# A change to a kernel

A Trainium2 kernel in raw Bass. Each change is traced through the code before it is run; then its result is given, and at the end why.

## The inputs

From the reference program:

~~~python
D_MODEL = 1024
BATCH = 1
SEQ = 512
DEPTH = 2
D_MLSTM = D_MODEL
N_MLSTM_HEADS = 4
MLSTM_HEAD_DIM = D_MLSTM // N_MLSTM_HEADS
D_CONV = D_MODEL
N_CONV_GROUPS = 8
D_MIX = D_MLSTM + D_CONV
D_IN_PROJ = 2 * D_MLSTM + 2 * D_CONV
MLSTM_CONV_K = 4
CONFORMER_CONV_K = 31
CHUNK = 128
D_FF = 4 * D_MODEL
N_ADA = 6
EPS = 1e-6
DEPTH_2 = 1
GRID_W = 64
CTX_LEN = 256
CONV_W = 1024
CONV_K = 3
N_HEADS = 16
HEAD_DIM = 64
ATTN_W = N_HEADS * HEAD_DIM
WIN_ROWS_MAX = 8
WIN_COLS = 16
ROPE_BASE = 10000.0
N_BRANCH = 2
IN_SIZES = [CONV_W] * 4 + [ATTN_W] * 4 + [D_MODEL] * N_BRANCH
IN_COLS = sum(IN_SIZES)
K_OFF = 4 * CONV_W + ATTN_W
V_END = 4 * CONV_W + 3 * ATTN_W
_drawn_inputs = setup_inputs
def setup_inputs(seed=0):
    out = dict(first_inputs(seed))
    for name, value in second_inputs(seed + 1).items():
        if name != "x":
            out[name + "_2"] = value
    return out
def setup_inputs(seed=0):
    import zlib
    import numpy as np
    out = dict(_drawn_inputs(seed))
    spreads = {}
    factors = {'b_conv_m': 4.333,
     'g_mh': 3.238,
     'b_dw': 3.922,
     'b_cn': 7.292,
     'conv_b_2': 8.0,
     'rpb_2': 8.0}
    for name, (base, spread) in spreads.items():
        noise = np.random.default_rng([zlib.crc32(name.encode()), seed]).standard_normal(out[name].shape)
        drawn = base * np.exp(spread * noise) if base else spread * noise
        out[name] = __import__('jax').numpy.asarray(drawn.astype(out[name].dtype))
    for name, factor in factors.items():
        out[name] = (out[name] * factor).astype(out[name].dtype)
    return out
~~~

## The kernel

This version passes the check below. Parts that the changes do not touch are left out, as marked.

~~~python
from collections import deque
from contextlib import ExitStack
import numpy as np
import concourse.bass as bass
from concourse import mybir
F32 = mybir.dt.float32
BF16 = mybir.dt.bfloat16
F32R = mybir.dt.float32r
ALU = mybir.AluOpType
ACT = mybir.ActivationFunctionType
AX = mybir.AxisListType
P = 128
D = 1024
T = 512
DT = D // P
DEPTH = 2
HEADS, HEAD_D = 4, 256
# ... lines 18 to 22 left out
GRID = 64
ROWS = T // GRID
CTX = 256
A_HEADS, A_DIM = 16, 64
WIN = 16
CH_COLS = P // ROWS
N_CH = T // P
K_COLS = 32
K_START = [0, 8, 24, 32]
TOEP = 48
# ... lines 33 to 38 stand in the diff
MLP_ORDER = ("up0", "up1", "down0", "up2", "down1", "up3", "down2", "down3")
# ... lines 40 to 47 left out
    def __init__(self, sem, step=1):
        self.sem, self.step = sem, step
        self.count, self.place = 0, {}
    def mark(self, *key):
        self.count += self.step
        assert self.place.setdefault(key, self.count) == self.count, key
        return self.sem
    def at(self, *key):
        return self.sem, self.place.get(key, 0)
    def latest(self):
        return self.sem, self.count
# ... lines 59 to 61 left out
    def wait_ge(self, sem, value):
        if isinstance(self.e, Dry):
            return
        assert value > 0, sem.name
        if self.seen.get(sem.name, 0) < value:
            self.seen[sem.name] = value
            self.engine.wait_ge(sem, value)
def block(key, src, is_split):
    src = src.rearrange("(k p) n -> p k n", p=P)
# ... lines 71 to 73 left out
    def gemm_blocks(key, w, row0, kt, col0, groups, between=(), first=0, skip=0):
# ... lines 75 to 110 left out
        for step in MLP_ORDER:
# ... lines 112 to 117 left out
    for key, col in (("q2", 4096), ("k2", 5120), ("v2", 6144), ("g_b", 9216), ("z_b", 7168)):
# ... lines 119 to 121 left out
        for key, col in (("z_a", 3072), ("b_gate", 0), ("c_gate", 1024), ("x_in", 2048)):
# ... lines 123 to 136 left out
        for step in (range(2, 6) if h == 0 else range(1, 6) if h == 1 else range(6)):
# ... lines 138 to 143 left out
        for step in range(3):
# ... lines 145 to 151 left out
        for kh in range(4):
# ... lines 153 to 162 left out
    while any(running) or any(waiting for _, _, waiting in queues):
# ... lines 164 to 174 left out
def build(nc, A, out):
    ctx = ExitStack()
    with ctx:
        signals = []
        def signal(name, step=1):
# ... lines 180 to 184 left out
        def at(name, slot, shape, dtype=F32, part=0):
            return nc.alloc_sbuf_tensor_at(name, shape, dtype, offset=base + int(slot * SLOT) + 4 * part)
# ... lines 187 to 195 left out
        par2 = at("params_second", 34, [P, 128])
        cols = at("columns", 34, [P, 384], part=128)
        ident = at("ident", 103, [P, P])
        ones = at("ones", 103, [P, P], part=128)
        misc = at("misc", 103, [P, 64], part=256)
# ... lines 201 to 207 stand in the diff
            return cols[:, width[0] - n:width[0]]
        mod = [column(48) for _ in range(DEPTH)]
# ... lines 210 to 234 left out
        qkv = {(s, h, m): at(f"{'qkv'[s]}{h}{m}", q_slot(h, m) + 4 * s, [P, T])
# ... lines 236 to 238 left out
        wg = at("w_gates_sb", 59, [P, 6, 32], part=256)
        a_hi = [at(f"a_hi{i}", 51, [P, T], F32R, part=(CONV_G + 1 + T) * i) for i in range(DT)]
        a_lo = [at(f"a_lo{i}", 24 + i, [P, T], F32R) for i in range(DT)]
# ... lines 242 to 248 stand in the diff
        v_t2 = [at(f"v_t{i}", 47 + 2 * i, [P, N_CH, HEAD_D]) for i in range(2)]
        pt2 = [[at(f"p_t{i}{j}", (96, 66)[i], [P, T - P * j], part=sum(T - P * n for n in range(j)))
                for j in range(N_CH)] for i in range(2)]
# ... lines 252 to 259 left out
        q2 = [at(f"q2_{i}", 59 + i, [P, T]) for i in range(DT)]
        k2 = [at(f"k2_{i}", 67 + i, [P, T]) for i in range(DT)]
        vw = at("v_windows", 75, [P, 2 * N_CH, D])
        kc = at("k_ctx", 91, [P, DT, CTX])
        vc = at("v_ctx", 95, [P, 2, D])
# ... lines 265 to 275 left out
        rot = at("rotation", 103, [P, P], part=320)
# ... lines 277 to 284 stand in the diff
        sz = [at(f"silu_za{i}", 91 + i, [P, T]) for i in range(4)]
# ... lines 286 to 296 left out
        mask_landed, out_landed = signal("mask_landed", 16), signal("out_landed", 16)
        toep_landed = [signal(f"toeplitz_landed{i}", 16) for i in range(2)]
        w_landed = [signal(f"w_landed{i}", 16) for i in range(RAW)]
        raw_free = [ctx.enter_context(nc.semaphore(f"raw_free{i}")) for i in range(RAW)]
        full = signal("bank_full")
        consts, rot_ready = signal("constants"), signal("rotation_ready")
        params_ready, cact_ready = signal("params_ready"), signal("cact_ready")
        x_even, x_odd, x_new = signal("x_even"), signal("x_odd"), signal("x_new")
        block_read, w_hi_ready = signal("block_read"), signal("w_hi_ready")
# ... lines 306 to 316 left out
        gates_ready, lf_act, row_step, rows_ready = (signal(n) for n in ("gates_ready", "forget_log", "row_step",
                                                                         "rows_ready"))
# ... lines 319 to 335 left out
        bias_ready, top_step, p_max, p_e, p_norm, p_turned = (signal(n) for n in ("bias_ready", "top_step", "p_max",
                                                                                  "p_exp2", "p_norm", "p_turned"))
        p_read, attn_read, attn_out = signal("p_read"), signal("p_turned_read"), signal("attn_out")
        gb_copied, zb_silu, zb_mul, zo_hi_ready, zo_ready = (signal(n) for n in ("g_b", "zb_silu", "zb_gated",
                                                                                 "zo_hi", "zo_ready"))
# ... lines 341 to 347 left out
        G_PRE_MIX, G_POST_MIX, G_PRE_MLP, G_POST_MLP, B_CONV_M, G_MH, B_DW, G_CN, B_CN = \
# ... lines 349 to 351 left out
        piece_no, n_pieces, slot_of, n_split = {}, 0, {}, 0
        for key, pieces, is_split in plan:
# ... lines 354 to 359 left out
        read_by = {}
# ... lines 361 to 363 left out
            def take(self, key, drained):
                while self.turn % 8 in self.open.values():
                    self.turn += 1
                i = self.turn % 8
                self.turn += 1
                if self.ends[i] is not None:
                    before, which = self.ends[i]
                    pe.wait_ge(*before.at(*which))
                self.ends[i], self.open[key], self.of[key] = drained, i, psum[i]
                return psum[i]
            def release(self, key):
                del self.open[key]
            def close(self, key):
                self.release(key)
                return full.mark(*key)
        class Feed:
            def __init__(self, make):
                self.make, self.next, self.ready, self.pieces = make, 0, set(), 0
            def step(self):
                key, pieces, is_split = plan[self.next]
                for n, piece in enumerate(pieces):
                    self.make(key, n, piece, is_split, self.pieces)
                    self.pieces += 1
                if is_split:
                    self.ready.add(key)
                self.next += 1
# ... lines 390 to 392 left out
            def need(self, key):
                while key not in self.ready:
                    self.step()
# ... lines 396 to 401 stand in the diff
        class Gemv:
# ... lines 403 to 411 left out
            def end(self, key, n):
# ... lines 413 to 440 left out
        banks = Banks()
# ... lines 442 to 456 left out
        def tensor_program():
# ... lines 458 to 498 left out
            def block_ready(key):
                for n in range(len(plan_pieces[key])):
                    p = piece_no[key] + n
                    pe.wait_ge(raw_free[p % RAW], p // RAW + 1)
            plan_pieces = {key: pieces for key, pieces, _ in plan}
            def three(ps, t, c0, hi, lo, first, last):
                pe.e.matmul(ps, w_lo[t][:, c0:c0 + P], hi, start=first, stop=False, skip_group_check=True)
                pe.e.matmul(ps, w_hi[t][:, c0:c0 + P], lo, start=False, stop=False, skip_group_check=True)
                return pe.e.matmul(ps, w_hi[t][:, c0:c0 + P], hi, start=False, stop=last, skip_group_check=True)
            def gemm_steps(key, group, kt, rhs, bank, drained, ctx_rhs=None, ctx_bank=None, ctx_drained=None):
                tiles = [4 * group + m for m in range(4)]
                ps = [banks.take(bank(n), drained(n)) for n in tiles]
                pairs = [2 * group + u for u in range(2)]
                ps2 = [banks.take(ctx_bank(u), ctx_drained(u)) for u in pairs] if ctx_rhs else []
                n_kh = kt // 4
                for kh in range(n_kh):
                    blk = (key, group, kh)
                    feed.need(blk)
                    t = slot_of[blk]
                    block_ready(blk)
                    last_kh = kh == n_kh - 1
                    for m in range(4):
                        for k in range(4):
                            yield
                            hi, lo, ready = rhs(4 * kh + k)
                            pe.wait_ge(*ready)
                            mm = three(ps[m][:, :], t, 512 * k + P * m, hi, lo, kh == 0 and k == 0, last_kh and k == 3)
                        if last_kh:
                            read_by[blk] = full, bank(tiles[m])
                            mm.then_inc(full.mark(*bank(tiles[m])), 1)
                        elif m == 3 and not ctx_rhs:
                            read_by[blk] = block_read, blk
                            mm.then_inc(block_read.mark(*blk), 1)
                        if ctx_rhs:
                            part = ps2[m // 2][:, (m % 2) * CTX:(m % 2 + 1) * CTX]
                            for k in range(4):
                                hi, lo, ready = ctx_rhs(4 * kh + k)
                                pe.wait_ge(*ready)
                                mm = three(part, t, 512 * k + P * m, hi, lo, kh == 0 and k == 0 and m % 2 == 0,
                                           last_kh and k == 3)
                            if last_kh and m % 2:
                                read_by[blk] = full, ctx_bank(pairs[m // 2])
                                mm.then_inc(full.mark(*ctx_bank(pairs[m // 2])), 1)
                            elif m == 3:
                                read_by[blk] = block_read, blk
                                mm.then_inc(block_read.mark(*blk), 1)
                        if m == 3:
                            gemv.sum_all()
                        if last_kh and m:
                            banks.release(bank(tiles[m - 1]))
                banks.release(bank(tiles[3]))
                for u in pairs if ctx_rhs else ():
                    banks.release(ctx_bank(u))
# ... lines 552 to 655 left out
            def layer(l):
# ... lines 657 to 666 left out
                for half in range(2):
# ... lines 668 to 671 left out
                    for hd in (2 * half, 2 * half + 1):
# ... lines 673 to 676 left out
                        for s in (2, 0, 1):
                            for m in range(2):
                                bank = ("qkv", l, s, hd, m)
                                ps = banks.take(bank, (qkv_act if m else qkv_dve, (l, s, hd, m)))
                                for k in range(2):
                                    j = 2 * (hd % 2) + k
                                    hi, lo = (xm if s == 2 else xc)[j]
                                    pe.wait_ge(*(xm_lo_ready if s == 2 else xc_ready).at(l, 4 * half + j))
                                    mm = three(ps[:, :], t, 512 * s + 256 * k + P * m, hi[:, :], lo[:, :], k == 0,
                                               k == 1)
                                read_by[blk] = full, bank
                                mm.then_inc(banks.close(bank), 1)
                bank = ("gates", l)
                ps = banks.take(bank, (gates_ready, (l,)))
                pe.wait_ge(*wg_landed.at(l))
                for s in range(3):
# ... lines 693 to 708 stand in the diff
                pe.wait_ge(*row_step.at(l, "c"))
                for j in range(N_CH):
                    m = pe.e.transpose(ps[:, 4 * j:4 * j + 4], row_c[:, j * P:(j + 1) * P], ident[0:4, 0:4])
                m.then_inc(banks.close(("c_col", l)), 1)
# ... lines 713 to 736 left out
                for step in MLP_ORDER:
                    q = int(step[-1])
                    for g in range(2):
                        if step[:2] == "up":
                            gemm(f"{step}_{l}", g, DT, h, lambda n: ("up", l, q, n), lambda n: (up_relu, (l, q, n)))
                        else:
                            gemm(f"{step}_{l}", g, DT, lambda k: (f1[q % 2][k][0][:, :], f1[q % 2][k][1][:, :],
                                                                  f_ready.at(l, q, k)),
# ... lines 745 to 784 stand in the diff
                h = h_tile("second")
# ... lines 786 to 797 left out
                    return gemm_steps("q2", g, DT, h, lambda n: ("q2", n), lambda n: (rope_raw, ("q2", n)))
                def hc(k):
                    return hc_hi[k][:, :], hc_lo[k][:, :], hc_ready.at(k)
                rotated("q2", 0, q_steps(0))
# ... lines 802 to 814 left out
                rotated("q2", 1, q_steps(1))
                for g in range(2):
                    rotated("k2", g, gemm_steps(
                        "k2", g, DT, h, lambda n: ("k2", n), lambda n: (rope_raw, ("k2", n)), hc,
                        lambda u: ("kc", u), lambda u: (kc_ready, (u,))))
# ... lines 820 to 837 left out
                for g in range(2):
# ... lines 839 to 845 left out
# ... lines 846 to 863 stand in the diff
# ... lines 864 to 867 left out
                for half in range(2):
                    for key, drained in (("z_a", za_silu), ("b_gate", za_gated), ("c_gate", cg_ready),
# ... lines 870 to 896 left out
            for j in range(N_CH):
                for half in range(2):
                    ps = banks.take(("out", j, half), ((out_dve, out_act)[half], (j,)))
                    for f in range(4):
                        n = 4 * half + f
                        pe.wait_ge(*x_new.at("second", n))
# ... lines 903 to 909 stand in the diff
                if is_split:
                    t = slot_of[key]
# ... lines 912 to 1057 left out
            def layer(l):
# ... lines 1059 to 1126 left out
                for half in range(2):
                    gemm(f"x_m{l}{half}", 0, DT, lambda n: x_m(4 * half + n), lambda: silu_xc(1))
                    gemm(f"z{l}{half}", 0, DT, lambda n: z(4 * half + n), beside_z)
                    for hd in (2 * half, 2 * half + 1):
                        feed.need((f"qkv{l}", hd, 0))
                        for s in (2, 0, 1):
                            act.wait_ge(*full.at("qkv", l, s, hd, 1))
                            act.e.activation(qkv[s, hd, 1][:, :], banks.of["qkv", l, s, hd, 1][:, :],
                                             ACT.Copy).then_inc(qkv_act.mark(l, s, hd, 1), 1)
                        taps.run(2)
# ... lines 1137 to 1143 stand in the diff
                feed.prefetch()
# ... lines 1145 to 1211 left out
                for step in MLP_ORDER:
                    q = int(step[-1])
                    for g in range(2):
# ... lines 1215 to 1233 stand in the diff
                act.wait_ge(*x_new.at("mlp1", DT - 1))
# ... lines 1235 to 1274 left out
                def v_evac(n):
# ... lines 1276 to 1282 left out
                    if n % 2:
# ... lines 1284 to 1287 left out
                        act.e.activation(vc_f[u % 2][:, :], banks.of["vc", u][:, :], ACT.Copy).then_inc(
                            vc_copied.mark(u), 1)
                for g in range(2):
                    gemm("v2", g, DT, v_evac)
# ... lines 1292 to 1325 stand in the diff
                    act.wait_ge(*zb_mul.at(n))
                    act.e.activation(zo[n][0][:, :], sg[r][:, :], ACT.Copy).then_inc(zo_hi_ready.mark(n), 1)
# ... lines 1328 to 1393 left out
            for j in range(N_CH):
                act.wait_ge(*full.at("out", j, 1))
                act.wait_ge(*full.at("w_o", DT - 1))
# ... lines 1397 to 1404 stand in the diff
                acc = gemv_acc[a][:, :]
# ... lines 1406 to 1418 left out
            def add(name, a, g, dst):
# ... lines 1420 to 1565 left out
            def layer(l):
# ... lines 1567 to 1633 left out
                            dve.e.tensor_copy(qkv[s, hd, 0][:, :], banks.of["qkv", l, s, hd, 0][:, :]).then_inc(
                                qkv_dve.mark(l, s, hd, 0), 1)
# ... lines 1636 to 1645 left out
                dve.e.tensor_scalar(row_lf[:, :], ps_f[0:4, :], 0.0, None, ALU.min).then_inc(row_step.mark(l, "min"), 1)
                dve.wait_ge(*row_step.latest())
                dve.e.tensor_tensor(row_lf[:, :], row_lf[:, :], row_t[:, :], ALU.subtract).then_inc(
                    row_step.mark(l, "lf"), 1)
                dve.wait_ge(*row_step.latest())
# ... lines 1651 to 1657 stand in the diff
                    row_step.mark(l, "m"), 1)
                dve.wait_ge(*row_step.latest())
                dve.e.tensor_scalar(row_negm[:, :], row_t[:, :], -1.0, None, ALU.mult).then_inc(
                    rows_ready.mark(l, "negm"), 1)
                dve.e.tensor_tensor(row_em[:, :], row_b[:, :], row_t[:, :], ALU.add).then_inc(row_step.mark(l, "em"), 1)
# ... lines 1663 to 1703 left out
                for step in MLP_ORDER:
                    q = int(step[-1])
                    for g in range(2):
                        gemm(f"{step}_{l}", g, DT,
# ... lines 1708 to 1748 stand in the diff
                scale_columns(s_2c, par2[:, 24:32], mod2c[:, 8:16], "ctx")
                feed.prefetch()
# ... lines 1751 to 1802 left out
                for g in range(2):
                    gemm("v2", g, DT, v_out)
                    for u in (2 * g, 2 * g + 1):
                        dve.wait_ge(*full.at("vc_t", u))
# ... lines 1807 to 1816 stand in the diff
                    if 0 <= n - 1 < len(work):
                        attention_normalise(n - 1)
                    if 0 <= n - 3 < len(work):
                        attention_out(n - 3)
# ... lines 1821 to 1827 stand in the diff
                    dve.e.tensor_tensor(zo[n][1][:, :], sg[r][:, :], zo[n][0][:, :].bitcast(F32),
                                        ALU.subtract).then_inc(zo_ready.mark(n), 1)
# ... lines 1830 to 1924 left out
        def pool_program():
# ... lines 1926 to 2028 left out
            def second():
# ... lines 2030 to 2040 left out
                def rope_times(key):
                    def evac(n):
# ... lines 2043 to 2045 left out
                        pool.e.tensor_tensor(t, t, rope[:, 0, :], ALU.mult).then_inc(rope_cos.mark(key, n), 1)
                    return evac
                for key in ("q2", "k2"):
                    for g in range(2):
# ... lines 2050 to 2083 stand in the diff
                    for g in range(2):
# ... lines 2085 to 2093 left out
            pool.e.memset(ones[:, :], 1.0).then_inc(consts.mark("ones"), 1)
            pool.e.memset(ident[:, :], 0.0).then_inc(consts.mark("zero"), 1)
            pool.e.memset(eps_col, EPS).then_inc(consts.mark("eps"), 1)
            pool.e.memset(one_col, 1.0).then_inc(consts.mark("one"), 1)
            pool.e.memset(ones_bf[:, :], 1.0).then_inc(consts.mark("ones_bf"), 1)
# ... lines 2099 to 2104 stand in the diff
            for l in range(DEPTH):
                layer(l)
            second()
        def sync_program():
# ... lines 2109 to 2128 left out
            def load_toeplitz(hd):
                r = hd % 2
                if hd >= 2:
                    sp.wait_ge(*bias_ready.at(hd - 2, 2))
                t = A["rpb_padded"]
                for qr in range(ROWS):
                    src = bass.AP(t.tensor, (hd * (2 * ROWS - 1) + qr) * RPB_W, [[1, CH_COLS], [RPB_W, ROWS], [1, TOEP]])
                    sp.e.dma_start(toep[r][CH_COLS * qr:CH_COLS * (qr + 1), :, :], src).then_inc(
                        toep_landed[r].mark(hd, qr), 16)
# ... lines 2138 to 2168 left out
            sp.e.dma_start(mask[:, :, :], A["mask"].rearrange("v p k -> p v k")).then_inc(mask_landed.mark(), 16)
            load_toeplitz(0)
# ... lines 2171 to 2187 stand in the diff
                for g in range(2):
# ... lines 2189 to 2247 left out
        kc = K_START[i] + np.arange(K_COLS)
# ... lines 2249 to 2269 left out
~~~

## The check

Each version is built for the chip and then run in the instruction-level simulator with its race detector on. The run must end, and the outputs must be finite and agree with the reference within bounds. A version can fail by a data race, a semaphore race, a deadlock, NaN or inf, wrong values, a read of memory that it has not written, or a refusal by the build. The simulator fills memory that was never written with NaN and refuses most reads of bytes that still belong to an earlier tile.

## Change 1, to the kernel above

~~~diff
--- before.py
+++ after.py
@@ -33,6 +33,7 @@
 RPB_W = 64
 SLOT = 2048
 NB = ROWS * K_COLS
+PAIR = (slice(0, A_DIM), slice(A_DIM, 2 * A_DIM))
 RAW, HL, PIECE = 4, 2, 1024
 LN_EXP = "natural_log_exp_and_others"
 GLU_B, GLU_A, X_M, Z = 3072, 2048, 0, 1024
@@ -201,7 +202,8 @@
         ones_bf = at("ones_bf", 103, [P, 2], BF16, part=448)
         eps_col, one_col = misc[:, 0:1], misc[:, 1:2]
         rowmax, rowsum, c_col = misc[:, 8:16], misc[:, 16:48], misc[:, 48:64]
-        gate_bias = [par2[0:8, 96 + l:97 + l] for l in range(DEPTH)]
+        gate_bias = [par2[:, 96 + l:97 + l] for l in range(DEPTH)]
+        gate_sel = at("gate_select", 103, [P, 2 * HEADS], part=456)
         width = [0]
         def column(n):
             width[0] += n
@@ -242,7 +244,7 @@
         a_sq = [at(f"a_sq{i}", 60 + i, [P, T]) for i in range(2)]
         a_rstd = [at(f"a_rstd{i}", 62 + i, [P, T]) for i in range(2)]
         x_old = at("x_old", 60, [P, DT, T])
-        g8 = at("gates", 75, [8, T])
+        gates_sb = at("gates", 75, [P, T])
         row_t, row_lf, row_ones = (at(n, s, [4, T]) for n, s in (("row_t", 96), ("row_lf", 97), ("row_ones", 98)))
         row_negm, row_em = at("row_negm", 100, [4, T]), at("row_em", 75, [4, T])
         row_b, row_c = at("row_b", 101, [4, T]), at("row_c", 102, [4, T])
@@ -277,8 +279,8 @@
         mask = at("mask", 51, [P, 3, NB])
         bias = [at(f"bias{i}", 52, [P, 3, NB], part=256 + 768 * i) for i in range(2)]
         toep = [at(f"toeplitz{i}", 55, [P, ROWS, TOEP], part=256 + ROWS * TOEP * i) for i in range(2)]
-        pr = [at(f"prob{i}", s, [P, T]) for i, s in enumerate((57, 58, 99))]
-        prt = [at(f"prob_t{i}", 100 + i, [P, T]) for i in range(3)]
+        pr = [at(f"prob{i}", s, [P, T]) for i, s in enumerate((57, 58, 99, 32, 30, 31))]
+        prt = [at(f"prob_t{i}", s, [P, T]) for i, s in enumerate((100, 101, 102, 33))]
         zo = [(at(f"zo_hi{i}", 67 + i, [P, T], F32R), at(f"zo_lo{i}", 75 + i, [P, T], F32R)) for i in range(DT)]
         yb = [at(f"y_b{i}", 83 + i, [P, T]) for i in range(DT)]
         sg = [at(f"sig_g{i}", 51 + i, [P, T]) for i in range(4)]
@@ -396,6 +398,11 @@
                 self.ready.remove(key)
                 while self.next < len(plan) and not self.ready:
                     self.step()
+            def both(self, key, group):
+                for blk in ((key, group, 0), (key, group, 1)):
+                    while blk not in self.ready:
+                        self.step()
+                    self.ready.remove(blk)
             def prefetch(self):
                 while self.next < len(plan) and plan[self.next][2] and len(self.ready) < HL:
                     self.step()
@@ -693,16 +700,20 @@
                     for m in range(2):
                         for hd in range(HEADS):
                             pe.wait_ge(*(qkv_act if m else qkv_dve).at(l, s, hd, m))
-                            mm = pe.e.matmul(ps[0:8, :], wg[:, 2 * s + m, 8 * hd:8 * hd + 8], qkv[s, hd, m][:, :],
-                                             start=(s, m, hd) == (0, 0, 0), stop=(s, m, hd) == (2, 1, HEADS - 1))
+                            mm = pe.e.matmul(ps[32 * hd:32 * hd + 32, :], wg[:, 2 * s + m, :], qkv[s, hd, m][:, :],
+                                             start=(s, m) == (0, 0), stop=(s, m) == (2, 1))
                 mm.then_inc(banks.close(bank), 1)
                 gemv.flush()
                 feed.prefetch()
                 head(l, 0, 0)
                 ps = banks.take(("forget", l), (row_step, (l, "min")))
                 pe.wait_ge(*gates_ready.at(l))
-                pe.e.matmul(ps[0:4, :], ident[0:8, 4:8], g8[:, :], start=True, stop=True).then_inc(
+                pe.wait_ge(*consts.at("gate_sel"))
+                pe.e.matmul(ps[0:4, :], gate_sel[:, HEADS:], gates_sb[:, :], start=True, stop=True).then_inc(
                     banks.close(("forget", l)), 1)
+                ps = banks.take(("input", l), (row_step, (l, "c")))
+                pe.e.matmul(ps[0:4, :], gate_sel[:, 0:HEADS], gates_sb[:, :], start=True, stop=True).then_inc(
+                    banks.close(("input", l)), 1)
                 head(l, 0, 1)
                 head(l, 1, 0)
                 ps = banks.take(("c_col", l), (rows_ready, (l, "c_col")))
@@ -745,40 +756,62 @@
                                  lambda n: ("down", l, q, n),
                                  lambda n: (y_copied, (c, n)) if q == 0 else (y_added, (c, q, n)))
                 finish_square(c)
-            def attention_scores(n):
-                hd, i = work[n]
-                e2, pb = hd // 2, A_DIM * (hd % 2)
-                part = slice(pb, pb + A_DIM)
-                ps = banks.take(("scores2", n), (p_e, (n, 1)))
-                qv = q2[e2][part, i * P:(i + 1) * P]
-                kv = k2[e2][part, :].rearrange("p (r c) -> p r c", r=ROWS)[:, :, K_START[i]:K_START[i] + K_COLS]
+            def attention_scores(u):
+                e2, i = work[u]
+                ps = [banks.take(("scores2", u, t), (p_e, (u, t, 1))) for t in range(2)]
                 pe.wait_ge(*roped.at("q2", e2))
                 pe.wait_ge(*roped.at("k2", e2))
                 pe.wait_ge(*kc_ready.at(e2 // 2))
-                pe.e.matmul(ps[:, 0:NB], qv, kv, start=True, stop=True)
-                pe.e.matmul(ps[:, NB:], qv, kc[part, e2, :], start=True, stop=True).then_inc(
-                    banks.close(("scores2", n)), 1)
-            def attention_turn(n):
-                ps = banks.take(("turn", n), (p_turned, (n,)))
-                pe.wait_ge(*p_norm.at(n))
+                kv = k2[e2][:, :].rearrange("p (r c) -> p r c", r=ROWS)[:, :, K_START[i]:K_START[i] + K_COLS]
+                for t, part in enumerate(PAIR):
+                    pe.e.matmul(ps[t][:, 0:NB], q2[e2][part, i * P:(i + 1) * P], kv[part], start=True, stop=True)
+                for t, part in enumerate(PAIR):
+                    pe.e.matmul(ps[t][:, NB:], q2[e2][part, i * P:(i + 1) * P], kc[part, e2, :], start=True,
+                                stop=True).then_inc(banks.close(("scores2", u, t)), 1)
+            def attention_turn(u):
+                for t in range(2):
+                    ps = banks.take(("turn", u, t), (p_turned, (u, t)))
+                    pe.wait_ge(*p_norm.at(u, t))
+                    for k in range(4):
+                        m = pe.e.transpose(ps[:, k * P:(k + 1) * P], pr[2 * (u % 3) + t][:, k * P:(k + 1) * P],
+                                           ident[:, :])
+                    m.then_inc(banks.close(("turn", u, t)), 1)
+            def attention_values(u):
+                e2, i = work[u]
+                bank = ("attn", e2)
+                ps = banks.take(bank, (attn_out, (e2,))) if i == 0 else banks.of[bank]
+                for t in range(2):
+                    pe.wait_ge(*p_turned.at(u, t))
                 for k in range(4):
-                    m = pe.e.transpose(ps[:, k * P:(k + 1) * P], pr[n % 3][:, k * P:(k + 1) * P], ident[:, :])
-                m.then_inc(banks.close(("turn", n)), 1)
-            def attention_values(n):
-                hd, i = work[n]
-                part = slice(A_DIM * (hd % 2), A_DIM * (hd % 2) + A_DIM)
-                bank = ("attn", hd)
-                ps = banks.take(bank, (attn_out, (hd,))) if i == 0 else banks.of[bank]
-                pe.wait_ge(*p_turned.at(n))
-                col = slice(A_DIM * hd, A_DIM * hd + A_DIM)
-                for k in range(4):
-                    vk = vw[:, 2 * i + k, col] if k < 2 else vc[:, k - 2, col]
-                    m = pe.e.matmul(ps[part, i * P:(i + 1) * P], vk, prt[n % 3][:, k * P:(k + 1) * P], start=k == 0,
-                                    stop=k == 3)
+                    for t, part in enumerate(PAIR):
+                        col = slice(P * e2 + A_DIM * t, P * e2 + A_DIM * t + A_DIM)
+                        vk = vw[:, 2 * i + k, col] if k < 2 else vc[:, k - 2, col]
+                        m = pe.e.matmul(ps[part, i * P:(i + 1) * P], vk, prt[2 * (u % 2) + t][:, k * P:(k + 1) * P],
+                                        start=k == 0, stop=k == 3)
                 if i == N_CH - 1:
                     m.then_inc(banks.close(bank), 1)
                 else:
-                    m.then_inc(attn_read.mark(n), 1)
+                    m.then_inc(attn_read.mark(u), 1)
+            def tile_steps(key, group, rhs, bank, drained):
+                feed.both(key, group)
+                blocks = [(key, group, kh) for kh in range(2)]
+                for blk in blocks:
+                    block_ready(blk)
+                for m in range(4):
+                    n = 4 * group + m
+                    ps = banks.take(bank(n), drained(n))
+                    for k in range(DT):
+                        hi, lo, ready = rhs(k)
+                        pe.wait_ge(*ready)
+                        mm = three(ps[:, :], slot_of[blocks[k // 4]], 512 * (k % 4) + P * m, hi, lo, k == 0, k == DT - 1)
+                        if m == 3 and k == 3:
+                            read_by[blocks[0]] = block_read, blocks[0]
+                            mm.then_inc(block_read.mark(*blocks[0]), 1)
+                        if k == DT - 1:
+                            read_by[blocks[1]] = full, bank(n)
+                            mm.then_inc(banks.close(bank(n)), 1)
+                        yield
+                feed.prefetch()
             def second():
                 gemv.flush()
                 mean_square("second")
@@ -846,18 +879,19 @@
                     vc_bank(2 * g + 1)
                 def g_b():
                     for g in range(2):
-                        yield from gemm_steps("g_b", g, DT, h, lambda n: ("g_b", n), lambda n: (gb_copied, (n,)))
+                        yield from tile_steps("g_b", g, h, lambda n: ("g_b", n), lambda n: (gb_copied, (n,)))
                 filler = g_b()
                 for _ in range(24):
                     next(filler)
-                for n in range(len(work) + 3):
-                    if n < len(work):
-                        attention_scores(n)
-                    if 0 <= n - 2 < len(work):
-                        attention_turn(n - 2)
-                    if 0 <= n - 3 < len(work):
-                        attention_values(n - 3)
-                    next(filler, None)
+                for u in range(len(work) + 3):
+                    if u < len(work):
+                        attention_scores(u)
+                    if u % 4 < 3 and u < len(work):
+                        next(filler)
+                    if 0 <= u - 2 < len(work):
+                        attention_turn(u - 2)
+                    if 0 <= u - 3 < len(work):
+                        attention_values(u - 3)
                 for _ in filler:
                     pass
                 for g in range(2):
@@ -903,7 +937,7 @@
                         m = pe.e.transpose(ps[:, f * P:(f + 1) * P], x[n][:, j * P:(j + 1) * P], ident[:, :])
                     m.then_inc(banks.close(("out", j, half)), 1)
         head_scores = {}
-        work = [(hd, i) for hd in range(A_HEADS) for i in range(N_CH)]
+        work = [(e2, i) for e2 in range(A_HEADS // 2) for i in range(N_CH)]
         def scalar_program():
             def feed_piece(key, n, piece, is_split, p):
                 s = p % RAW
@@ -1137,7 +1171,7 @@
                 taps.run(1)
                 act.wait_ge(*full.at("gates", l))
                 act.wait_ge(*params_ready.at(2))
-                act.e.activation(g8[:, :], banks.of["gates", l][0:8, :], ACT.Identity, bias=gate_bias[l]).then_inc(
+                act.e.activation(gates_sb[:, :], banks.of["gates", l][:, :], ACT.Identity, bias=gate_bias[l]).then_inc(
                     gates_ready.mark(l), 1)
                 table[0] = False
                 ln_exp_table()
@@ -1215,19 +1249,22 @@
                         gemm(f"{step}_{l}", g, DT,
                              (lambda n: up_evac(q, n)) if step[:2] == "up" else (lambda n: down_evac(q, n)))
                 finish_square(c)
-            def attention_exp(n):
-                c3, c8 = n % 3, n % 8
-                neg, s1, s2 = rowsum[:, c8:c8 + 1], rowsum[:, 8 + c8:9 + c8], rowsum[:, 16 + c8:17 + c8]
-                ps = banks.of["scores2", n]
-                act.wait_ge(*p_max.at(n))
-                act.e.activation(pr[c3][:, 0:NB], pr[c3][:, 0:NB], ACT.Exp, bias=neg, accum_out=s1).then_inc(
-                    p_e.mark(n, 0), 1)
-                act.e.activation(pr[c3][:, NB:], ps[:, NB:], ACT.Exp, bias=neg, accum_out=s2).then_inc(p_e.mark(n, 1), 1)
-            def attention_turn(n):
-                act.wait_ge(*full.at("turn", n))
-                if n >= 3:
-                    act.wait_ge(*attn_free(n - 3))
-                act.e.activation(prt[n % 3][:, :], banks.of["turn", n][:, :], ACT.Copy).then_inc(p_turned.mark(n), 1)
+            def attention_exp(u):
+                for t in range(2):
+                    c8, prob = (2 * u + t) % 8, pr[2 * (u % 3) + t]
+                    neg, s1, s2 = rowsum[:, c8:c8 + 1], rowsum[:, 8 + c8:9 + c8], rowsum[:, 16 + c8:17 + c8]
+                    act.wait_ge(*p_max.at(u, t))
+                    act.e.activation(prob[:, 0:NB], prob[:, 0:NB], ACT.Exp, bias=neg, accum_out=s1).then_inc(
+                        p_e.mark(u, t, 0), 1)
+                    act.e.activation(prob[:, NB:], banks.of["scores2", u, t][:, NB:], ACT.Exp, bias=neg,
+                                     accum_out=s2).then_inc(p_e.mark(u, t, 1), 1)
+            def attention_turn(u):
+                for t in range(2):
+                    act.wait_ge(*full.at("turn", u, t))
+                    if u >= 2:
+                        act.wait_ge(*attn_free(u - 2))
+                    act.e.activation(prt[2 * (u % 2) + t][:, :], banks.of["turn", u, t][:, :], ACT.Copy).then_inc(
+                        p_turned.mark(u, t), 1)
             def second():
                 mean_square("second")
                 modulate("second", mod2[:, 0:8])
@@ -1292,34 +1329,35 @@
                 def gb_copy(n):
                     act.wait_ge(*full.at("g_b", n))
                     act.wait_ge(*spilled.at("second"))
+                    if n >= 6:
+                        act.wait_ge(*full.at("turn", len(work) - 1, 1))
                     act.e.activation(sgb[n][:, :], banks.of["g_b", n][:, :], ACT.Copy).then_inc(gb_copied.mark(n), 1)
                 def g_b():
                     for g in range(2):
-                        for kh in range(2):
-                            feed.need(("g_b", g, kh))
-                            for m in range(4):
+                        feed.both("g_b", g)
+                        for m in range(4):
+                            for k in range(DT):
+                                if k == DT - 1:
+                                    gb_copy(4 * g + m)
+                                if (m, k) == (3, DT - 1):
+                                    feed.prefetch()
                                 yield
-                                yield
-                                yield
-                                yield
-                                if kh == 1 and m:
-                                    gb_copy(4 * g + m - 1)
-                        gb_copy(4 * g + 3)
                 filler = g_b()
                 for _ in range(24):
                     next(filler)
-                for n in range(len(work) + 3):
-                    if n < len(work):
-                        attention_exp(n)
-                    if 0 <= n - 2 < len(work):
-                        attention_turn(n - 2)
-                    next(filler, None)
+                for u in range(len(work) + 3):
+                    if u < len(work):
+                        attention_exp(u)
+                    if u % 4 < 3 and u < len(work):
+                        next(filler)
+                    if 0 <= u - 2 < len(work):
+                        attention_turn(u - 2)
                 for _ in filler:
                     pass
                 def zb_evac(n):
                     r = n % 4
                     act.wait_ge(*full.at("z_b", n))
-                    act.wait_ge(*attn_out.at(A_HEADS - 1))
+                    act.wait_ge(*attn_out.at(DT - 1))
                     if n >= 4:
                         act.wait_ge(*zo_ready.at(n - 4))
                     act.e.activation(sg[r][:, :], banks.of["z_b", n][:, :], ACT.Silu).then_inc(zb_silu.mark(n), 1)
@@ -1397,8 +1435,8 @@
                 act.e.activation(y_tok[:, j, 512:1024], banks.of["out", j, 1][:, :], ACT.Copy).then_inc(
                     out_act.mark(j), 1)
         def attn_free(n):
-            hd, i = work[n]
-            return full.at("attn", hd) if i == N_CH - 1 else attn_read.at(n)
+            e2, i = work[n]
+            return full.at("attn", e2) if i == N_CH - 1 else attn_read.at(n)
         def vector_program():
             cut_no = [0]
             def cut(name, a, g, dst):
@@ -1651,7 +1689,8 @@
                 dve.e.tensor_tensor_scan(row_b[:, :], row_ones[:, :], row_lf[:, :], 0.0, ALU.mult, ALU.add).then_inc(
                     row_step.mark(l, "b"), 1)
                 dve.wait_ge(*row_step.latest())
-                dve.e.tensor_tensor(row_c[:, :], g8[0:4, :], row_b[:, :], ALU.subtract).then_inc(
+                dve.wait_ge(*full.at("input", l))
+                dve.e.tensor_tensor(row_c[:, :], banks.of["input", l][0:4, :], row_b[:, :], ALU.subtract).then_inc(
                     row_step.mark(l, "c"), 1)
                 dve.wait_ge(*row_step.latest())
                 dve.e.tensor_tensor_scan(row_t[:, :], row_ones[:, :], row_c[:, :], 0.0, ALU.mult, ALU.max).then_inc(
@@ -1708,41 +1747,51 @@
                              (lambda n: up_evac(q, n)) if step[:2] == "up" else (lambda n: down_evac(q, n)))
                 gate_columns(g_mlpo[l], p[:, G_POST_MLP:G_POST_MLP + 8], mod[l][:, 40:48], c)
                 residual(c, y, lambda n: y_added.at(c, 3, n), g_mlpo[l], lambda n: x[n])
-            def attention_max(n):
-                hd, i = work[n]
-                c3, c8 = n % 3, n % 8
-                ps = banks.of["scores2", n]
-                top, neg = rowmax[:, c8:c8 + 1], rowsum[:, c8:c8 + 1]
-                dve.wait_ge(*full.at("scores2", n))
-                if n >= 8:
-                    dve.wait_ge(*p_norm.at(n - 8))
-                dve.e.reduce_max(top, ps[:, NB:], AX.X).then_inc(top_step.mark(n, 0), 1)
-                dve.wait_ge(*top_step.latest())
-                dve.wait_ge(*bias_ready.at(hd, 2))
-                if n >= 3:
-                    dve.wait_ge(*full.at("turn", n - 3))
-                dve.e.tensor_tensor_reduce(pr[c3][:, 0:NB], ps[:, 0:NB], bias[hd % 2][:, (0, 1, 1, 2)[i], :], 1.0, top,
-                                           ALU.add, ALU.max, neg).then_inc(top_step.mark(n, 1), 1)
-                dve.wait_ge(*top_step.latest())
-                dve.e.tensor_scalar(neg, neg, -1.0, None, ALU.mult).then_inc(p_max.mark(n), 1)
-            def attention_normalise(n):
-                c3, c8 = n % 3, n % 8
-                s1, s2 = rowsum[:, 8 + c8:9 + c8], rowsum[:, 16 + c8:17 + c8]
-                dve.wait_ge(*p_e.at(n, 1))
-                dve.e.tensor_tensor(s1, s1, s2, ALU.add).then_inc(top_step.mark(n, 2), 1)
-                dve.wait_ge(*top_step.latest())
-                dve.e.reciprocal(s1, s1).then_inc(top_step.mark(n, 3), 1)
-                dve.wait_ge(*top_step.latest())
-                dve.e.tensor_scalar(pr[c3][:, :], pr[c3][:, :], s1, None, ALU.mult).then_inc(p_norm.mark(n), 1)
-            def attention_out(n):
-                hd, i = work[n]
+            def attention_max(u):
+                e2, i = work[u]
+                for step in range(3):
+                    for t in range(2):
+                        hd, c8, prob = 2 * e2 + t, (2 * u + t) % 8, pr[2 * (u % 3) + t]
+                        ps = banks.of["scores2", u, t]
+                        top, neg = rowmax[:, c8:c8 + 1], rowsum[:, c8:c8 + 1]
+                        if step == 0:
+                            dve.wait_ge(*full.at("scores2", u, t))
+                            if u >= 4:
+                                dve.wait_ge(*p_norm.at(u - 4, t))
+                            dve.e.reduce_max(top, ps[:, NB:], AX.X).then_inc(top_step.mark(u, t, 0), 1)
+                        elif step == 1:
+                            v = (0, 1, 1, 2)[i]
+                            dve.wait_ge(*top_step.at(u, t, 0))
+                            dve.wait_ge(*bias_ready.at(hd, v))
+                            if u >= 3:
+                                dve.wait_ge(*full.at("turn", u - 3, t))
+                            dve.e.tensor_tensor_reduce(prob[:, 0:NB], ps[:, 0:NB], bias[t][:, v, :], 1.0, top, ALU.add,
+                                                       ALU.max, neg).then_inc(top_step.mark(u, t, 1), 1)
+                        else:
+                            dve.wait_ge(*top_step.at(u, t, 1))
+                            dve.e.tensor_scalar(neg, neg, -1.0, None, ALU.mult).then_inc(p_max.mark(u, t), 1)
+            def attention_normalise(u):
+                for step in range(3):
+                    for t in range(2):
+                        c8, prob = (2 * u + t) % 8, pr[2 * (u % 3) + t]
+                        s1, s2 = rowsum[:, 8 + c8:9 + c8], rowsum[:, 16 + c8:17 + c8]
+                        if step == 0:
+                            dve.wait_ge(*p_e.at(u, t, 1))
+                            dve.e.tensor_tensor(s1, s1, s2, ALU.add).then_inc(top_step.mark(u, t, 2), 1)
+                        elif step == 1:
+                            dve.wait_ge(*top_step.at(u, t, 2))
+                            dve.e.reciprocal(s1, s1).then_inc(top_step.mark(u, t, 3), 1)
+                        else:
+                            dve.wait_ge(*top_step.at(u, t, 3))
+                            dve.e.tensor_scalar(prob[:, :], prob[:, :], s1, None, ALU.mult).then_inc(p_norm.mark(u, t), 1)
+            def attention_out(u):
+                e2, i = work[u]
                 if i < N_CH - 1:
                     return
-                part = slice(A_DIM * (hd % 2), A_DIM * (hd % 2) + A_DIM)
-                dve.wait_ge(*full.at("attn", hd))
-                dve.e.tensor_copy(q2[hd // 2][part, :].rearrange("p (r i a) -> p i r a", r=ROWS, i=N_CH),
-                                  banks.of["attn", hd][part, :].rearrange("p (i r a) -> p i r a", i=N_CH,
-                                                                          r=ROWS)).then_inc(attn_out.mark(hd), 1)
+                dve.wait_ge(*full.at("attn", e2))
+                dve.e.tensor_copy(q2[e2][:, :].rearrange("p (r i a) -> p i r a", r=ROWS, i=N_CH),
+                                  banks.of["attn", e2][:, :].rearrange("p (i r a) -> p i r a", i=N_CH,
+                                                                       r=ROWS)).then_inc(attn_out.mark(e2), 1)
             def second():
                 gemv.flush()
                 scale_columns(s_2, par2[:, 24:32], mod2[:, 8:16], "second")
@@ -1807,10 +1856,8 @@
                         dve.e.tensor_copy(vc[:, :, 2 * u * P:2 * u * P + 2 * P],
                                           banks.of["vc_t", u][:, :].rearrange("p (j n) -> p j n", j=2)).then_inc(
                             vc_ready.mark(u), 1)
-                for key in ("g_b", ):
-                    for g in range(2):
-                        for kh in range(2):
-                            feed.need((key, g, kh))
+                for g in range(2):
+                    feed.both("g_b", g)
                 for n in range(len(work) + 3):
                     if n < len(work):
                         attention_max(n)
@@ -1821,7 +1868,7 @@
                 def zb_evac(n):
                     r = n % 4
                     dve.wait_ge(*zb_silu.at(n))
-                    dve.wait_ge(*attn_out.at(2 * n + 1))
+                    dve.wait_ge(*attn_out.at(n))
                     dve.e.tensor_tensor(sg[r][:, :], sg[r][:, :], q2[n][:, :], ALU.mult).then_inc(zb_mul.mark(n), 1)
                     dve.wait_ge(*zo_hi_ready.at(n))
                     dve.wait_ge(*zb_mul.at(n))
@@ -2050,34 +2097,35 @@
                         gemm(key, g, DT, rope_times(key))
                 for g in range(2):
                     gemm("v2", g, DT)
-                def make_bias(hd):
-                    r = hd % 2
-                    pool.wait_ge(*toep_landed[r].at(hd, ROWS - 1))
-                    pool.wait_ge(*mask_landed.at())
-                    if hd >= 2:
-                        pool.wait_ge(*top_step.at((hd - 2) * N_CH + N_CH - 1, 1))
-                    for v, off in enumerate((16, 8, 0)):
-                        end = TOEP - 1 - off
-                        src = toep[r][:, ::-1, end - K_COLS + 1:end + 1][:, :, ::-1]
-                        pool.e.tensor_tensor(bias[r][:, v, :].rearrange("p (k b) -> p k b", k=ROWS), src,
+                def make_bias(e2, v):
+                    for t in range(2):
+                        hd = 2 * e2 + t
+                        pool.wait_ge(*toep_landed[t].at(hd, ROWS - 1))
+                        pool.wait_ge(*mask_landed.at())
+                        if e2:
+                            pool.wait_ge(*top_step.at((e2 - 1) * N_CH + (0, 2, 3)[v], t, 1))
+                        end = TOEP - 1 - (16, 8, 0)[v]
+                        src = toep[t][:, ::-1, end - K_COLS + 1:end + 1][:, :, ::-1]
+                        pool.e.tensor_tensor(bias[t][:, v, :].rearrange("p (k b) -> p k b", k=ROWS), src,
                                              mask[:, v, :].rearrange("p (k b) -> p k b", k=ROWS), ALU.add).then_inc(
                             bias_ready.mark(hd, v), 1)
                 def g_b():
                     for g in range(2):
-                        for kh in range(2):
-                            feed.need(("g_b", g, kh))
-                            for _ in range(16):
-                                yield
+                        feed.both("g_b", g)
+                        for n in range(4 * DT):
+                            if n == 4 * DT - 1:
+                                feed.prefetch()
+                            yield
                 filler = g_b()
-                make_bias(0)
+                for v in range(3):
+                    make_bias(0, v)
                 for _ in range(24):
                     next(filler)
-                for n in range(len(work) + 3):
-                    if n < len(work):
-                        hd, i = work[n]
-                        if i == 1 and hd + 1 < A_HEADS:
-                            make_bias(hd + 1)
-                    next(filler, None)
+                for u, (e2, i) in enumerate(work):
+                    if u % 4 < 3:
+                        next(filler)
+                    if i != 1 and e2 < A_HEADS // 2 - 1:
+                        make_bias(e2 + 1, (0, None, 1, 2)[i])
                 for _ in filler:
                     pass
                 for key in ("z_b", "w_out_attn"):
@@ -2099,6 +2147,12 @@
             pool.wait_ge(*consts.at("zero"))
             pool.e.affine_select(out=ident[:, :], in_=ident[:, :], compare_op=ALU.not_equal, fill=1.0, base=0,
                                  pattern=[[-1, P]], channel_multiplier=1).then_inc(consts.mark("ident"), 1)
+            pool.wait_ge(*consts.at("ident"))
+            pool.e.tensor_copy(gate_sel[:, :], ident[:, 0:8]).then_inc(consts.mark("gate_sel", 0), 1)
+            for hd in range(1, HEADS):
+                pool.wait_ge(*consts.at("gate_sel", hd - 1))
+                pool.e.tensor_tensor(gate_sel[:, :], gate_sel[:, :], ident[:, 40 * hd:40 * hd + 8], ALU.add).then_inc(
+                    consts.mark(*(("gate_sel", hd) if hd < HEADS - 1 else ("gate_sel", ))), 1)
             mean_square("mix0")
             feed.first(8)
             feed.prefetch()
@@ -2171,17 +2225,20 @@
             load_toeplitz(1)
             def g_b():
                 for g in range(2):
-                    for kh in range(2):
-                        feed.need(("g_b", g, kh))
-                        for _ in range(16):
-                            yield
+                    feed.both("g_b", g)
+                    for n in range(4 * DT):
+                        if n == 4 * DT - 1:
+                            feed.prefetch()
+                        yield
             filler = g_b()
             for _ in range(24):
                 next(filler)
-            for n, (hd, i) in enumerate(work):
-                if i == 1 and hd + 2 < A_HEADS:
-                    load_toeplitz(hd + 2)
-                next(filler, None)
+            for u, (e2, i) in enumerate(work):
+                if u % 4 < 3:
+                    next(filler)
+                if i == 1 and e2 < A_HEADS // 2 - 1:
+                    load_toeplitz(2 * e2 + 2)
+                    load_toeplitz(2 * e2 + 3)
             for _ in filler:
                 pass
             for key in ("z_b", "w_out_attn"):
~~~

### Trace

1. The hunks in order.
- `PAIR`: two 64-partition slices.
- `gate_bias` becomes `par2[:, 96 + l:97 + l]` on all 128 partitions. `gate_sel` [P, 8] is new, at slot 103 part 456.
- `g8` [8, T] becomes `gates_sb` [P, T], still at slot 75.
- `pr` grows to six tiles (57, 58, 99, 32, 30, 31) and `prt` to four (100, 101, 102, 33).
- `Feed.both` takes two split blocks at once.
- Tensor engine: gates go to four 32-row bands, and an "input" bank is added. Attention handles a head pair per unit, keyed `(u, t)`. `tile_steps` does g_b one output tile at a time. `work` has 32 units.
- Scalar: bias over 128 rows, paired exp and turn, and `gb_copy` waits for the last turn when n >= 6.
- Vector: `row_c` reads PSUM, max and normalise interleave two heads, `attention_out` copies 128 partitions.
- Pool: bias per `(e2, v)`, and `gate_sel` is built.
- Sync: two Toeplitz loads per pair.

2. Gate arithmetic. The weights are `wg[:, 2 * s + m, :]`, 32 columns, and the output is `ps[32 * hd:32 * hd + 32, :]`. Head hd wants columns 8hd..8hd+7, which land on rows 40hd..40hd+7: 0, 40, 80, 120. `gate_sel` sums `ident[:, 40 * hd:40 * hd + 8]`, ending at 120:128. Column j therefore picks rows j, 40+j, 80+j and 120+j. Input is 0:4 and forget is 4:8, as `ident[0:8, 4:8]` was. The arithmetic agrees.

3. Do four open groups in one bank clear each other? `start=(s, m) == (0, 0)` fires once per hd. The Trainium skill's PSUM page says a start clears the bank only on the quadrants written, and each hd owns one quadrant. Output partitions 0, 32, 64 and 96 are the column-tile positions. No clearing crosses bands.

4. The bias. Beside rows 0..7, rows 40.., 80.. and 120.. of `par2` columns 96 and 97 now enter the sum, and every other row enters multiplied by zero. They must be written and finite, and zero on rows 40.., 80.. and 120... The fill of `par2` is left out. The full-height operands `par2[:, 24:32]` show that other columns use all partitions, but do not settle these two. This stays an open risk.

5. `gates_sb` against `row_em`, both at slot 75. The first writer of `row_em` is Vector, after `row_c`, which waits `full.at("input", l)`. Both PE reads of `gates_sb` are issued by then, and matmuls complete in order, so the overwrite is ordered. `row_c` has one PSUM input, which is legal. The "input" bank drains on `row_step` "c", and PE issues it before `head(l, 0, 1)`, so no cycle arises there.

6. `gate_sel` marks: keys ("gate_sel", 0), 1, 2, then ("gate_sel",). Each add waits for the previous one and PE waits for the last. Part 456+8=464 lies above `rot` (320..448) and `ones_bf` (448), and below 512.

7. Scores. t=0 uses partitions 0..63 and t=1 uses 64..127, two row tiles that may run together. The skill forbids different row tiles in one bank at the same time. Here `ps[0]` and `ps[1]` are separate banks, both open together, and each bank sees one row tile. This closes on `ps = [banks.take(("scores2", u, t), ...) for t in range(2)]`.

8. Values. Both halves write one bank at partitions 0..63 and 64..127, as column tiles in disjoint quadrants. Starts at k=0 clear bits only in their own quadrants, and finished columns keep their data. The last matmul carries the increment, and completion is in order, so t=0 is covered. Legal.

9. Reuse of `pr`, middle trip u=7: tiles 2 and 3, last held by u=4. Vector waits `full.at("turn", 4, t)` before writing 0:NB, and Scalar writes NB: after `p_max(7, t)`, hence later. `prt` at u=7 is 2 and 3; Scalar waits `attn_free(5)`, whose increment PE issued in iteration 8. Scalar turns 7 in iteration 9, so no cycle. The `rowsum` columns (14, 15)%8 = 6, 7 were last used by u=3, already normalised.

10. First write of slots 30 and 31, at u=2. `sgb` needs `spilled.at("second")`, and its slots are unseen; the n >= 6 wait suggests 6 and 7 lie on 30 and 31. Is the spill ordered before Vector? PE takes g_b0, 1, 2, two scores, g_b3, two scores: eight banks. `scores2(2, 0)` reuses g_b0's bank and waits `gb_copied(0)`, which follows the spill wait. Vector waits for that score, so the order holds. Slot 32 at u=1 lacks this chain, and its other users are not printed.

11. `gb_copy(6)` is filler step 56, and 24+24=48 steps are spent when the loop ends. The wait on turn 31 is therefore met after PE issued it. No hang.

12. Feed for g_b. Block (0,0) is last read at m=3, k=3 and marked there; (0,1) is marked by the last tile's full. Prefetch comes at step 32, which is u=9 (nexts at u=0,1,2,4,5,6,8,9). PE issues step 32 at u=9 after scores(9). Those need Vector and bias for pairs 0..2 only, built by u=7. Pool at u=8 waits for Toeplitz 6, which Sync issues at u=9 after its prefetch. That prefetch needs raw slots of g_b group 0, already split. PE's step 33 at u=10 waits on splits issued at u=9. No cycle among these.

13. Vector calls `feed.both("g_b", 1)` before any attention. If Vector split weights, it would wait for PE step 28, behind `p_norm(0)`: a hang. The removed loop needed all four blocks at the same point, and (1,1) would have waited for old step 32, also behind attention. Since that version ended, Vector's step holds no such wait for these blocks.

14. Bank rotation. At most attn and one g_b bank stay open, so a bank returns after about six takes. `turn(u-2)` then mostly meets a drain by exp(u-1), and `scores(u)` mostly meets turn(u-4). Scalar issues both without needing PE's blocked work. `attn_out` follows in Vector before max(u+1).

15. Bias reuse: v=0, 1, 2 wait for units 0, 2, 3 of the earlier pair through `top_step.at(..., t, 1)`, matching the variants `(0, 1, 1, 2)`. Toeplitz reloads wait `bias_ready.at(hd - 2, 2)`, and the full count of eight DMAs is waited for. Own-engine `top_step` waits name in-order increments. `attention_out` overwrites `q2[e2]` after `full.at("attn", e2)`, past every read of the pair.

16. Weighing. No printed line gives a failure. The riskiest new access is `pr` on slots 30 and 31, closed at the start by `gb_copied(0)` and at the end by `act.wait_ge(*full.at("turn", len(work) - 1, 1))`. Behind it stand the unseen rows of `par2` (NaN or wrong values if not zero) and the unseen users of slots 32 and 33. The forecast is a pass.

Verdict before the run: it passes the check (chance of passing: 74 in 100).

### Result

The version deadlocked.

~~~text
DeadlockException: Deadlock detected!
simulate(): machine quiescent with 6 timeline(s) still parked — deadlock:
  Core 0: PL waits for SP, SP waits for PL.
  Core 0: PL is stuck at I-21105 (EventSemaphore, just before kernel.py:2109): toeplitz_landed0 (Sem109) is 384 and must be >= 512. SP I-22204 (DMACopy, kernel.py:2190) would add 16, but comes 4 instructions after I-22196, where SP is stuck; 39 more instructions would add to it.
  Core 0: SP is stuck at I-22196 (DMACopy, kernel.py:2174): raw_free0 (Sem115) is 97 and must be >= 98. PL I-21111 (TensorTensor, kernel.py:1980) would add 1, but comes 4 instructions after I-21105, where PL is stuck; 18 more instructions would add to it.
  Core 0: ACT is stuck at I-14566 (EventSemaphore, just before kernel.py:1266): bank_full (Sem119) is 542 and must be >= 543. PE I-9442 (Matmult, kernel.py:776) would add 1, but comes 9 instructions after I-9432, where PE is stuck; 181 more instructions would add to it.
  Core 0: PE is stuck at I-9432 (EventSemaphore, just before kernel.py:512): raw_free0 (Sem115) is 97 and must be >= 98. PL I-21111 (TensorTensor, kernel.py:1980) would add 1, but comes 4 instructions after I-21105, where PL is stuck; 18 more instructions would add to it.
  Core 0: DVE is stuck at I-19075 (TensorCopy, kernel.py:1792): bank_full (Sem119) is 542 and must be >= 545. PE I-9442 (Matmult, kernel.py:776) would add 1, but comes 9 instructions after I-9432, where PE is stuck; 181 more instructions would add to it.
~~~

## Trying a fix

Pool's wait for `toeplitz_landed0` at 512 is head 6: each load adds 8 times 16, and 384 covers heads 0, 2 and 4. Pool waits in `make_bias(3, 0)` at u=8. Sync issues `load_toeplitz(6)` at u=9, but only after `next(filler)`. That is filler step 32, whose `feed.prefetch()` needs `raw_free0` at 98. Pool adds it in its own step 32 at u=9, behind the Toeplitz wait. PE waits for 98 too, as piece 388; Sync, wanting the same count, likely loads piece 392, ahead of the splits. So trace step 12 errs on raw slots. ACT and DVE wait for PE. The change put the filler before the loads; the old loop had loads first. A repair can free the loads from that prefetch. Restoring the order in Sync's loop does so, keeping every wait; no other printed loop loads Toeplitz data.

~~~diff
--- before.py
+++ after.py
@@ -2235,9 +2235,9 @@
                 next(filler)
             for u, (e2, i) in enumerate(work):
-                if u % 4 < 3:
-                    next(filler)
                 if i == 1 and e2 < A_HEADS // 2 - 1:
                     load_toeplitz(2 * e2 + 2)
                     load_toeplitz(2 * e2 + 3)
+                if u % 4 < 3:
+                    next(filler)
             for _ in filler:
                 pass
~~~

At u=9 Sync now loads heads 6 and 7 first. Their waits on `bias_ready` for heads 4 and 5 are met by Pool at u=7. Pool then passes u=8 and splits at u=9, which frees Sync's prefetch and PE's step 33. Later pairs meet no prefetch inside the loop, since step 64 falls after it. No wait or address moves. The unseen users of slots 32 and 33 and rows of `par2` could still hide a race or wrong values, so a pass is likely but not sure. Chance of passing: 77 in 100.

The patched version passed the check.

The run confirms that Sync's order closed the cycle: loads ahead of the refill let the kernel finish. The patch cures the fault and keeps the change whole; it gives up issuing the u=9 refill ahead of those loads. The forecast's "No wait or address moves" is wrong on waits: those on `bias_ready` in `load_toeplitz` now precede the filler step. Piece 392 and Pool's split rest on left-out lines. The patched version was not run on a chip.

## Why change 1 failed

The rule that decides the case is that a blocking wait in one engine's program holds back everything behind it, so two engines must not each stand in front of the increment that the other needs. It comes from the message and the code's order. Before the change, Sync loaded head `hd + 2` at i=1 ahead of `next(filler)`, while Pool made head `hd + 1`, so a load was issued one head early. A chip would hang too (not run): the Trainium skill's hang page names unsatisfiable semaphore waits as a cause.

The trace in hindsight. Step 12 went wrong, and step 16 rested on it. Step 12 found the pair: Pool at u=8 waits for Toeplitz 6, "which Sync issues at u=9 after its prefetch". It then closed the suspicion with "That prefetch needs raw slots of g_b group 0, already split", without deriving any `raw_free` value. Its last claim, that PE waits "on splits issued at u=9", is true but sits behind Pool's blocked wait, so it closes nothing.

The warning was in the diff. Pool now asks for pair e2+1 at i=0 and Sync loads that pair at i=1, with a blocking feed step between. The step count of 32 places the prefetch exactly there. The patched version still loads at i=1; taking the feed step out from between was enough.

To carry over. When a change moves a load, its consumer or a blocking step beside either in two engines' interleaved programs, list both engines' blocking waits in order at each trip. Where a wait, here one for a refill, stands in front of the load, derive its semaphore value and check that the increment does not come after the consumer's wait.
